# A change to a kernel

A Trainium2 kernel in raw Bass for eight cores. Each change is traced through the code before it is run; then its result is given, and at the end why.

## The inputs

From the reference program:

~~~python
D_MODEL = 1024
BATCH = 16
SEQ = 2048
DEPTH = 2
HEAD_DIM = 64
ROPE_THETA = 10000.0
BLOCK = 128
NORM_EPS = 1e-6
NEG_INF = -1e30
DA_HEADS = D_MODEL // (2 * HEAD_DIM)
DA_QK = DA_HEADS * 2 * HEAD_DIM
DA_V = DA_HEADS * 2 * HEAD_DIM
WINDOW = 128
SW_HEADS = D_MODEL // HEAD_DIM
SW_KV_HEADS = 4
SW_GROUP = SW_HEADS // SW_KV_HEADS
FFN_HIDDEN = ((8 * D_MODEL // 3 + 255) // 256) * 256
N_A = DEPTH // 2
N_B = DEPTH - N_A
def setup_inputs(seed: int = 0) -> dict:
    key = jax.random.key(seed)
    ks = jax.random.split(key, 24)
    f32 = jnp.float32
    def w(k, shape, fan_in):
        return jax.random.normal(k, shape, f32) * (fan_in ** -0.5)
    def gain(k, shape):
        return 1.0 + 0.02 * jax.random.normal(k, shape, f32)
    x = jax.random.normal(ks[0], (BATCH, SEQ, D_MODEL), f32)
    offset = jax.random.randint(ks[1], (BATCH, 1), 0, 4096, dtype=jnp.int32)
    positions = jnp.arange(SEQ, dtype=jnp.int32)[None, :] + offset
    return {
        'x': x,
        'positions': positions,
        'attn_norm': gain(ks[2], (DEPTH, D_MODEL)),
        'ffn_norm': gain(ks[3], (DEPTH, D_MODEL)),
        'w_gate_up': w(ks[4], (DEPTH, D_MODEL, 2 * FFN_HIDDEN), D_MODEL),
        'w_down': w(ks[5], (DEPTH, FFN_HIDDEN, D_MODEL), FFN_HIDDEN),
        'da_w_qkv': w(ks[6], (N_A, D_MODEL, 2 * DA_QK + DA_V), D_MODEL),
        'da_q_norm': gain(ks[7], (N_A, 2, HEAD_DIM)),
        'da_k_norm': gain(ks[8], (N_A, 2, HEAD_DIM)),
        'da_lambda': 0.1 * jax.random.normal(ks[9], (N_A, 4, HEAD_DIM), f32),
        'da_subln': gain(ks[10], (N_A, 2 * HEAD_DIM)),
        'da_w_o': w(ks[11], (N_A, DA_V, D_MODEL), DA_V),
        'kv_norm': gain(ks[12], (D_MODEL,)),
        'w_kv': w(ks[13], (D_MODEL, 2 * SW_KV_HEADS * HEAD_DIM), D_MODEL),
        'k_norm': gain(ks[14], (HEAD_DIM,)),
        'sw_w_q': w(ks[15], (N_B, D_MODEL, SW_HEADS * HEAD_DIM), D_MODEL),
        'sw_q_norm': gain(ks[16], (N_B, HEAD_DIM)),
        'sw_sinks': 0.5 * jax.random.normal(ks[17], (N_B, SW_HEADS), f32),
        'sw_w_o': w(ks[18], (N_B, SW_HEADS * HEAD_DIM, D_MODEL), SW_HEADS * HEAD_DIM),
    }
~~~

## The kernel

This version passes the check below. Parts that the changes do not touch are left out, as marked.

~~~python
import math
from contextlib import ExitStack
import numpy as np
import concourse.bass as bass
import concourse.mybir as mybir
from concourse.bass_utils import run_bass_kernel_spmd
F32 = mybir.dt.float32
BF16 = mybir.dt.bfloat16
I32 = mybir.dt.int32
ALU = mybir.AluOpType
AF = mybir.ActivationFunctionType
AX = mybir.AxisListType
D = 1024
S_LEN = 2048
NSEQ = 2
T = 512
NST = 4
NMT = S_LEN // T
NT = NSEQ * NMT
HID = 2816
NHC = 22
NDN = 11
EPS = 1e-6
NRING = 5
NX = 12
NSTG = 4
LAMBDA_INIT = 0.8 - 0.6 * math.exp(-0.3 * 0)
P_AN0, P_AN1, P_FN0, P_FN1, P_KVN = 0, 8, 16, 24, 32
P_QN0, P_KN0, P_SUB, P_KN1, P_QN1 = 40, 41, 42, 43, 44
P_SINK = 45
P_LAM = 61
P_INVF = 61 + 256
NPC = P_INVF + 1
C_ID, C_MCUR, C_MPREV, C_BONES, C_OMEAN, C_RPERM = 0, 128, 256, 384, 512, 640
NCC = 768
SLABS = ["qk%d" % n for n in range(8)] + ["v0_%d_%d" % (hf, q) for hf in range(2) for q in range(2)]
SLABS += ["wo0_%d" % n for n in range(4)] + ["gu0_%d" % i for i in range(NHC)] + ["dn0_%d" % k for k in range(NDN)]
SLABS += ["k1"] + ["q1_%d" % n for n in range(4)] + ["v1"] + ["wo1_%d" % n for n in range(4)]
SLABS += ["gu1_%d" % i for i in range(NHC)] + ["dn1_%d" % k for k in range(NDN)]
NSLAB = len(SLABS)
SLAB_ID = {s: i for i, s in enumerate(SLABS)}
def layers(s):
    return s < NT, s >= 1
def job_order(s):
    l0, l1 = layers(s)
    a = [(0, j) for j in range(16 if s == 0 else 8)] if l0 else []
    b = [(1, j) for j in range(10)] if l1 else []
    if l0 and l1:
        out = a[:4] + b[:5] + a[4:5] + b[5:8] + a[5:6] + b[8:] + a[6:]
    else:
        out = a + b
    return out, [(2, j) for j in range(8, 16)] if s + 1 < NT else []
NZ = [len(job_order(s)[0]) for s in range(NT + 1)]
JOBS = [job_order(s)[0] + job_order(s)[1] for s in range(NT + 1)]
JB = [sum(len(j) for j in JOBS[:s]) for s in range(NT + 2)]
def job_tile(s, k):
    return s + (0, -1, 1)[JOBS[s][k][0]]
def raw_banks():
    bank, before, held = [], [], {}
    for s in range(NT + 1):
        for k in range(len(JOBS[s])):
            n = JB[s] + k
            b = (0, 1, 2, 4)[n % 4] if k < NZ[s] else n % 2
            bank.append(b)
            before.append(held.get(b))
            held[b] = n
    return bank, before
RAW, RAW_BEFORE = raw_banks()
def n_values(s):
    l0, l1 = layers(s)
    return (4 if l1 else 0) + (8 if l0 else 0)
VB = [sum(n_values(q) for q in range(s)) for s in range(NT + 2)]
def swa_units(mt):
    units = []
    for st in range(NST):
        blks = [(st * 128, st, C_MPREV)] if 4 * mt + st > 0 else []
        blks.append((128 + st * 128, st + 1, C_MCUR))
        for g in range(2):
            for bi, blk in enumerate(blks):
                units.append((st, g, bi == 0, bi == len(blks) - 1) + blk)
    return units
def att_steps(u):
    return [(h, j) for h in range(8) for j in range(4 * (u % NMT) + 4)]
def prob_bases():
    bw, ba, n = [], [], 0
    for s in range(NT + 1):
        l0, l1 = layers(s)
        bw.append(n)
        n += len(swa_units((s - 1) % NMT)) if l1 else 0
        ba.append(n)
        n += len(att_steps(s)) if l0 else 0
    return bw, ba
PBW, PBA = prob_bases()
def norm_order():
    order = [(0, 0)]
    for s in range(NT + 1):
        l0, l1 = layers(s)
        order += [(3, s - 1)] if l1 else []
        if l0:
            order += [(1, s)] + ([(0, s + 1)] if s + 1 < NT else []) + [(2, s)]
    return {k: i for i, k in enumerate(order)}
def mask_counts():
    out, n = [], 0
    for s in range(NT + 1):
        l0, l1 = layers(s)
        for _ in swa_units((s - 1) % NMT) if l1 else []:
            n += 1
            out.append((n, True))
        for h, j in att_steps(s) if l0 else []:
            diag = j >= 4 * (s % NMT)
            n += int(diag)
            out.append((n, diag))
    return out
MASKED = mask_counts()
NORD = norm_order()
COST = {"raw": 0.87, "bon": 0.22, "rot": 0.22, "sS": 0.22, "sAV": 0.48, "S": 0.22, "AV": 0.48, "t1": 0.35, "t0": 0.35, "ss": 0.22,
        "wo1": 0.87, "g1": 0.87, "u1": 0.87, "wo0": 1.73, "dn1": 2.4, "dn0": 2.4, "nm": 0.7, "g0": 1.73, "u0": 1.73}
def cost(it):
    if it[0] == "gap":
        return it[1]
    if it[0] == "vv":
        return 0.87
    return COST.get(it[0], 0.0)
def weave(a, b):
    ta, tb = sum(map(cost, a)) or 1.0, sum(map(cost, b)) or 1.0
    out, i, j, ca, cb = [], 0, 0, 0.0, 0.0
    while i < len(a) or j < len(b):
        if j == len(b) or (i < len(a) and ca / ta <= cb / tb):
            ca += cost(a[i])
            out.append(a[i])
            i += 1
        else:
            cb += cost(b[j])
            out.append(b[j])
            j += 1
    return [it for it in out if it[0] != "gap"]
def norm_items(k, done_with_sums):
    return done_with_sums + [("rst", k)] + [("nm", k, c) for c in range(8)]
def z_items(s):
    l0, l1 = layers(s)
    n = NZ[s]
    vals = ([("vv", 0, st, 0) for st in range(NST)] if l1 else []) + ([("vv", 1, v, hf) for v in range(8) for hf in range(2)] if l0 else [])
    out = []
    chunks = [("nm", 2, c) for c in range(8)]
    if l1 and not l0:
        out += [("ss", 2, 7), ("rst", 2)] + chunks
    for k in range(n + 3):
        if k < n:
            out += [("raw", k, 0), ("raw", k, 1)]
        if 0 <= k - 1 < n:
            out.append(("bon", k - 1))
        if l0 and l1:
            if k == 0:
                out += [("ss", 2, 7), ("rst", 2)]
            if 1 <= k < 4:
                out += chunks[3 * k - 3:3 * k]
        if k >= n and vals:
            out.append(vals.pop(0))
        if 0 <= k - 3 < n:
            out.append(("rot", k - 3))
        if k >= n and vals:
            out.append(vals.pop(0))
    units = []
    if l1:
        nu = len(swa_units((s - 1) % NMT))
        for k in range(nu + 2):
            if k < nu:
                units.append(("sS", k, 0))
            if 0 <= k - 1 < nu:
                units.append(("smk", k - 1))
            if k >= 2:
                units.append(("sAV", k - 2))
            if k < nu:
                units.append(("sS", k, 1))
    return out + weave(units, vals) + ([("halo",)] if l1 else [])
def x_items(s):
    l0, l1 = layers(s)
    att, dense, up = [], [], []
    if l0:
        steps = att_steps(s)
        for k in range(len(steps) + 2):
            if k < len(steps):
                att.append(("S", k, 0))
            if 0 <= k - 1 < len(steps) and steps[k - 1][1] >= 4 * (s % NMT):
                att.append(("mk", k - 1))
            if k >= 2:
                h, j = steps[k - 2]
                if j == 0 and h > 0:
                    att.append(("gap", 0.8))
                att.append(("AV", k - 2))
                if j == 1 and h % 2 == 0 and h > 0:
                    att.append(("tail", h // 2 - 1))
            if k < len(steps):
                att.append(("S", k, 1))
    if l1:
        dense += [("gap", 1.0)] + [("t1", st) for st in range(NST)]
        for o in range(8):
            dense.append(("wo1", o, 0))
            if o > 0:
                dense.append(("ss", 3, o - 1))
            dense += [("wo1", o, 1), ("sq", 3, o)]
        dense += norm_items(3, [("gap", 1.0), ("ss", 3, 7), ("gap", 2.0)])
        for i in range(NHC):
            up += [("g1", i, 0), ("g1", i, 1), ("u1", i, 0), ("u1", i, 1)]
    n = att.index(("S", 18, 0)) if l0 and l1 and s % NMT < NMT - 1 else 0
    return weave(att[:n], dense if n else []) + weave(att[n:], up if n else dense + up)
def y_items(s):
    l0, l1 = layers(s)
    nxt = s + 1 < NT
    a, b = [], []
    if l1:
        for o in range(8):
            b += [("dn1", o, 0), ("dn1", o, 1), ("xo", o)]
            if o < 4 and l0:
                b.append(("xr", 4 + o))
    if l0:
        if not l1:
            a += [("xr", 4 + o) for o in range(4)]
        a += [("gap", 6.0), ("tail", 3), ("gap", 5.0)] + [("t0", st) for st in range(NST)] + [("gap", 1.0)]
        for o in range(8):
            a.append(("wo0", o))
            if o > 0:
                a.append(("ss", 1, o - 1))
            a.append(("sq", 1, o))
        a += [("gap", 1.0)] + norm_items(1, [("ss", 1, 7)]) + [("gap", 1.0)]
        if nxt:
            a[a.index(("t0", 3)) + 1:a.index(("t0", 3)) + 1] = [("pos",)] + [("xs", c) for c in range(4)]
    out = weave(a, b)
    if not l0:
        return out
    early = []
    for i in range(NHC):
        early.append(("g0", i))
        if nxt:
            if i == 0:
                early += [("xl", c) for c in range(4)]
            if i < 6:
                early += [("tab", 3 * i + q) for q in range(3)]
            if 3 <= i < 7:
                early += [("sq", 0, 2 * (i - 3)), ("sq", 0, 2 * (i - 3) + 1)]
        early.append(("u0", i))
        if nxt:
            if 3 <= i < 7:
                early += [("ss", 0, 2 * (i - 3)), ("ss", 0, 2 * (i - 3) + 1)]
            if i == 6:
                early.append(("rst", 0))
            if 7 <= i < 11:
                early += [("nm", 0, 2 * (i - 7)), ("nm", 0, 2 * (i - 7) + 1)]
        if i == 10:
            out += early
            early = []
    late = early
    for o in range(8):
        late.append(("dn0", o, 0))
        if o > 0:
            late.append(("ss", 2, o - 1))
        late += [("dn0", o, 1), ("sq", 2, o)]
    keys = []
    for k in range(NZ[s], len(JOBS[s])):
        keys += [("raw", k, 0), ("raw", k, 1), ("gap", 2.0), ("bon", k), ("gap", 6.0), ("rot", k), ("gap", 1.5)]
    return out + weave(keys, late)
PROLOGUE = [("xl", c) for c in range(4)] + [("xs", c) for c in range(4)] + [("pos",)] + [("tab", k) for k in range(18)]
for _c in range(8):
    PROLOGUE += [("sq", 0, _c), ("ss", 0, _c)]
PROLOGUE += [("cast", 0), ("cast", 1), ("rst", 0)] + [("nm", 0, c) for c in range(8)] + [("cast", n) for n in range(2, NRING)]
ITEMS = [z_items(s) + x_items(s) + y_items(s) for s in range(NT + 1)]
def item_slabs(s, it):
    kind = it[0]
    if kind == "raw":
        l, j = JOBS[s][it[1]]
        if l == 1:
            return [(s, "k1" if j < 2 else "q1_%d" % ((j - 2) // 2))]
        return [(s + l // 2, "qk%d" % (j // 2))]
    if kind == "vv":
        return [(s, "v1" if it[1] == 0 else "v0_%d_%d" % (it[2] // 4, it[3]))]
    if kind in ("wo0", "wo1"):
        return [(s, "%s_%d" % (kind, it[1] // 2))]
    if kind in ("g0", "u0", "g1", "u1"):
        return [(s, "gu%s_%d" % (kind[1], it[1]))]
    if kind in ("dn0", "dn1"):
        b = it[1] * NHC + it[2] * 11
        return [(s, "%s_%d" % (kind, k)) for k in range(b // 16, (b + 10) // 16 + 1)]
    return []
def load_order():
    order = []
    for s in range(NT + 1):
        for it in ITEMS[s]:
            order += [k for k in item_slabs(s, it) if k not in order[-400:]]
    return order
LOADS = load_order()
LOAD_ID = {k: n for n, k in enumerate(LOADS)}
CASTS = [name for s, name in LOADS if s == (0 if name in SLABS[:SLAB_ID["k1"]] else 1)]
CAST_ID = {name: m for m, name in enumerate(CASTS)}
FIRST_L1 = SLAB_ID["k1"]
def is_cast(n):
    s, name = LOADS[n]
    return s == (0 if SLAB_ID[name] < FIRST_L1 else 1)
# ... lines 298 to 300 left out
        for i, it in enumerate(ITEMS[s]):
# ... lines 302 to 311 left out
CAST_AT = cast_places()
SLAB_GAIN = {"k1": P_KVN, "v1": P_KVN}
SLAB_GAIN.update(("q1_%d" % n, P_AN1) for n in range(4))
def build_program():
# ... lines 316 to 318 left out
    dr["x"] = nc.dram_tensor("x", [NT, 128, 8, T], F32, kind="ExternalInput").ap()
    dr["pos"] = nc.dram_tensor("pos", [NSEQ, S_LEN], I32, kind="ExternalInput").ap()
    dr["w"] = nc.dram_tensor("w", [NSLAB, 128, 2048], F32, kind="ExternalInput").ap()
    dr["params"] = nc.dram_tensor("params", [128, NPC], F32, kind="ExternalInput").ap()
    dr["consts"] = nc.dram_tensor("consts", [128, NCC], F32, kind="ExternalInput").ap()
    out_d = nc.dram_tensor("out", [NT, 128, 8, T], F32, kind="ExternalOutput").ap()
    wscr = nc.dram_tensor("wscr", [NSLAB, 128, 2048], BF16).ap()
    def sb(name, shape, dt):
        return es.enter_context(nc.sbuf_tensor(name, shape, dt))
    def sem(name):
        return es.enter_context(nc.semaphore(name))
# ... lines 330 to 340 left out
    PT = [sb("PT%d" % i, [128, 1024], BF16) for i in range(3)]
# ... lines 342 to 348 left out
    t1 = [sb("t1_%d" % i, [128, T], F32) for i in range(2)]
# ... lines 350 to 353 left out
    sqn = [sb("sqn%d" % i, [128, T], BF16) for i in range(2)]
    rn = sb("rn", [128, T], F32)
# ... lines 356 to 360 left out
    prm = sb("prm", [128, NPC], F32)
    epsb = sb("epsb", [128, 1], F32)
# ... lines 363 to 366 left out
    ps = es.enter_context(nc.psum_tensor("ps", [128, 8 * 512], F32))
# ... lines 368 to 379 left out
    p_ss, p_raw, p_bon, p_rot, p_v, p_sc, p_av = sem("p_ss"), sem("p_raw"), sem("p_bon"), sem("p_rot"), sem("p_v"), sem("p_sc"), sem("p_av")
# ... lines 381 to 386 left out
    a_sin, a_sq, a_ln, a_rst, a_qsq, a_qln, a_qrs = sem("a_sin"), sem("a_sq"), sem("a_ln"), sem("a_rst"), sem("a_qsq"), sem("a_qln"), sem("a_qrs")
    a_v, a_p, a_oln, a_ors, a_par, a_cw = sem("a_v"), sem("a_p"), sem("a_oln"), sem("a_ors"), sem("a_par"), sem("a_cw")
# ... lines 389 to 391 left out
    d_h = [sem("d_h%d" % k) for k in range(4)]
# ... lines 393 to 398 left out
    def bank(b, c0=0, n=512):
        return ps[:, b * 512 + c0: b * 512 + c0 + n]
    def cc(off, n=128):
        return cbf[:, off:off + n]
    def slab_view(n, stride):
        return ring[n % NRING][:].rearrange("p (kc n) -> p kc n", n=stride)
    def xc(t, c):
        return xb[:, (8 * t + c) % NX, :]
    def x_loads(t, c):
        return sum(1 for q in range(t + 1) for k in range(8) if (8 * q + k) % NX == (8 * t + c) % NX)
    def x_ready(t, c):
        return x_in[(8 * t + c) % NX], 16 * x_loads(t, c)
    def x_free(t, c):
        n = x_loads(t, c) - 1
        return (x_out[(8 * t + c) % NX], 16 * n) if n else None
# ... lines 414 to 446 left out
    def rot_bank(s, k):
        return 5 + (JB[s] + k) % 2 if k < NZ[s] else 2
    def rope_done(n):
        return (d_rope, (n + 1) // 2), (g_rope, n // 2)
    def rot_free(n):
        return (d_rope, (n + 1) // 2) if n % 2 else (d_t2, n)
    def rope_row(s, k):
        l, j = JOBS[s][k]
        if l == 1:
            return K1T[:, j, 128:640] if j < 2 else q1T[:, j - 2, :]
        tok0 = (job_tile(s, k) % NMT) * T
        return hC[:, j, :] if j < 8 else KT0[:, j - 8, tok0:tok0 + T]
    def halo_count(t):
        return 2 * (t - t // NMT)
    def pe_program(pe):
        arrived = set()
        def weights(s, name):
            n = LOAD_ID[(s, name)]
            if n not in arrived:
                arrived.add(n)
                if is_cast(n):
                    pe.wait_ge(a_cw, CAST_ID[name] + 1)
                    pe.wait_ge(d_cw, CAST_ID[name] + 1)
                else:
                    pe.wait_ge(ring_in[n % NRING], in_value[n])
            return n
        def project(s, name, colo, act, b, kcs=range(8), h_in=None):
            sv = slab_view(weights(s, name), 256)
            for kc in kcs:
                if h_in:
                    pe.wait_ge(h_in[0], h_in[1] + kc + 1)
                mm = pe.matmul(bank(b), lhsT=sv[:, kc, colo:colo + 128], rhs=act[:, kc, :], start=(kc == 0), stop=(kc == 7))
            return mm
        def stats(t, k, c):
            n = 8 * NORD[(k, t)] + c
            pe.wait_ge(a_sq, n + 1)
            b = {0: 2, 1: 4, 2: 7, 3: 7}[k]
            pe.matmul(bank(b), lhsT=cc(C_OMEAN), rhs=sqn[n % 2][:], start=(c == 0), stop=(c == 7)).then_inc(p_ss, 1)
        def raw(s, k, half):
            n = JB[s] + k
            l, j = JOBS[s][k]
            b = RAW[n]
            if half == 0:
                if RAW_BEFORE[n] is not None:
                    pe.wait_ge(d_qn, RAW_BEFORE[n] + 1)
                if k < 4 and s > 0:
                    if b == 4:
                        pe.wait_ge(d_res[0], 16 * s - 1)
                    elif b == 2:
                        pe.wait_ge(*rot_free(JB[s]))
                if k == NZ[s] and s > 0:
                    pe.wait_ge(d_res[1], 16 * s)
                if l != 1 and (k == 0 or k == NZ[s]):
                    pe.wait_ge(d_h[0], 8 * (job_tile(s, k) + 1))
            kcs = range(4 * half, 4 * half + 4)
            if l != 1:
                mm = project(s + l // 2, "qk%d" % (j // 2), (j % 2) * 128, hA, b, kcs)
            elif j < 2:
                mm = project(s, "k1", j * 128, hB, b, kcs, h_in=(d_h[2], 8 * (s - 1)) if j == 0 else None)
            else:
                mm = project(s, "q1_%d" % ((j - 2) // 2), (j % 2) * 128, hB, b, kcs)
            if half:
                mm.then_inc(p_raw, 1)
        def bones(s, k):
            n = JB[s] + k
            pe.wait_ge(a_qsq, n + 1)
            if n >= 1:
                pe.wait_ge(a_qln, n)
            pe.matmul(bank(3), lhsT=cc(C_BONES), rhs=sqj[n % 2][:], start=True, stop=True).then_inc(p_bon, 1)
        def rotate(s, k):
            n = JB[s] + k
            pe.wait_ge(d_qn, n + 1)
            b = rot_bank(s, k)
            if k >= NZ[s]:
                if n >= 1:
                    pe.wait_ge(*rot_free(n))
            elif n >= 2:
                pe.wait_ge(*rot_free(n - 1))
                if k < 2 and b == 5 and s > 0:
                    pe.wait_ge(d_res[0], 16 * s)
            pe.matmul(bank(b), lhsT=cc(C_RPERM), rhs=qnb[n % 3][:], start=True, stop=True).then_inc(p_rot, 1)
        def values(s, l0, i, half):
            v = i + (4 if l0 and s >= 1 else 0)
            b = (7, 0, 1)[v % 3]
            if half == 0:
                if v >= 3:
                    pe.wait_ge(a_v, VB[s] + v - 2)
                elif v > 0:
                    last = max(n for n in range(JB[s], JB[s] + NZ[s]) if RAW[n] == b)
# ... lines 536 to 566 left out
        def window_values(s, ui):
# ... lines 568 to 571 left out
            if ui == 0:
                pe.wait_ge(a_v, VB[s] + 4)
                pe.wait_ge(d_qn, JB[s] + NZ[s])
            for half in range(2):
                for i in range(4):
# ... lines 577 to 584 left out
        def scores(u, k, half):
            mt = u % NMT
            h, j = att_steps(u)[k]
            step = PBA[u] + k
            st0 = max(0, j - 4 * mt)
            N = (NST - st0) * 128
            if k == 0 and half == 0:
                for w in rope_done(JB[u] + NZ[u]):
                    pe.wait_ge(*w)
            if step > 0:
                pe.wait_ge(a_p, 2 * step - 1 + half)
            p0 = 64 * half
            pe.matmul(bank(5 + half, 0, N), lhsT=KT0[p0:p0 + 64, h, j * 128:(j + 1) * 128], rhs=hC[p0:p0 + 64, h, st0 * 128:T],
                      start=True, stop=True, tile_position=(p0, 0)).then_inc(p_sc, 1)
        def attend(u, k):
            mt = u % NMT
            h, j = att_steps(u)[k]
            step = PBA[u] + k
            st0 = max(0, j - 4 * mt)
            pt = PT[step % 3]
            if MASKED[step][1]:
                pe.wait_ge(d_mask, MASKED[step][0])
            elif k + 2 >= len(att_steps(u)):
                pe.wait_ge(a_p, 2 * step + 2)
            if k == 0:
                pe.wait_ge(a_v, VB[u + 1])
                if u == 2:
                    pe.wait_ge(g_init, 5)
                if u > 0:
                    pe.wait_ge(d_ob1, 12 * u)
            for b in range(3):
                if j == 0 and h > 0:
                    pe.wait_ge(d_av, 3 * (8 * u + h - 1) + b + 1)
                groups = [(st, b) for st in range(st0, 3)] if b < 2 else [(3, 0), (3, 1)]
                for st, c in groups:
                    p0 = c * 512 + (st - st0) * 128
                    q = st if b < 2 else c
                    mm = pe.matmul(bank(2 + b, q * 129, 129), lhsT=pt[:, p0:p0 + 128], rhs=V0[:, j, h, 0:129],
                                   start=(j == 0 and q == 0), stop=(j == 4 * mt + st), skip_group_check=True)
            mm.then_inc(p_av, 1)
        def transposes(t, l, st):
            if l == 0:
                pe.wait_ge(d_ob, 8 * t + 8)
                b = 5 + st % 2
            else:
                pe.wait_ge(d_ob1, 12 * t + 3 * st + 3)
                b = st % 2
                if st < 2:
                    pe.wait_ge(a_v, VB[t + 2])
            if st >= 2:
                pe.wait_ge(a_tr[l], 4 * t + st - 1)
# ... lines 636 to 639 left out
        def out_proj(s, l, o, kcs):
            t = s - l
            if o == 0 and kcs[0] == 0:
                pe.wait_ge(a_tr[l], 4 * t + 4)
            if o >= 2 and kcs[0] == 0:
                pe.wait_ge(d_res[l], 16 * t + o - 1)
            mm = project(s, "wo%d_%d" % (l, o // 2), (o % 2) * 128, hB, (2 if l == 0 else 0) + o % 2, kcs)
            if kcs[-1] == 7:
                mm.then_inc(p_wo[l], 1)
        def gate_up0(u, i, up):
            n = NHC * u + i
            if i >= 2:
                if up:
                    pe.wait_ge(d_hid[0], n - 1)
                else:
                    pe.wait_ge(a_sg[0], n - 1)
            elif up and i == 1 and u > 0:
                pe.wait_ge(d_res[1], 16 * u)
            mm = project(u, "gu0_%d" % i, 128 * up, hC, 4 + 2 * (i % 2) + up, h_in=(d_h[1], 8 * u) if i == 0 and not up else None)
            mm.then_inc(p_u[0] if up else p_g[0], 1)
        def gate_up1(s, i, up, half):
            t = s - 1
            q = 2 * i + up
            if half == 0 and q >= 3:
                if (q - 3) % 2:
                    pe.wait_ge(d_hid[1], NHC * t + (q - 3) // 2 + 1)
                else:
                    pe.wait_ge(d_sg1, NHC * t + (q - 3) // 2 + 1)
            mm = project(s, "gu1_%d" % i, 128 * up, hA, (0, 1, 7)[q % 3], range(4 * half, 4 * half + 4),
                         h_in=(d_h[3], 8 * t) if q == 0 else None)
            if half:
                mm.then_inc(p_u[1] if up else p_g[1], 1)
        def down(s, l, o, half):
            t = s - l
# ... lines 674 to 727 left out
        for it in PROLOGUE:
            if it[0] == "ss":
                stats(0, 0, it[2])
        for s in range(NT + 1):
            zs = len(z_items(s))
            for n, it in enumerate(ITEMS[s]):
                if it[0] == "ss":
                    k = it[1]
                    t = {0: s + 1, 1: s, 2: s - 1 if n < zs else s, 3: s - 1}[k]
# ... lines 737 to 739 left out
    def act_program(act):
        def square(t, k, c):
            n = 8 * NORD[(k, t)] + c
            if k == 0:
                if c < 4:
                    act.wait_ge(*x_ready(t, c))
                    src = xc(t, c)
                else:
                    act.wait_ge(st_in[c - 4], 16 * (t + 1))
                    src = stage[:, c - 4, :]
            else:
                l = 0 if k < 3 else 1
                act.wait_ge(d_res[l], 16 * t + (8 if k == 2 else 0) + c + 1)
                src = xc(t, c)
            if n >= 2:
                act.wait_ge(p_ss, n - 1)
            act.activation(out=sqn[n % 2][:], in_=src, func=AF.Square).then_inc(a_sq, 1)
        def recip_root(t, k):
            m = NORD[(k, t)]
            b = {0: 2, 1: 4, 2: 7, 3: 7}[k]
            act.wait_ge(p_ss, 8 * m + 8)
            if k == 0 and t > 0:
                act.wait_ge(d_h[1], 8 * t)
            act.activation(out=rn[:], in_=bank(b), func=AF.Ln, bias=epsb[:, 0:1], scale=1.0).then_inc(a_ln, 1)
            act.wait_ge(a_ln, m + 1)
            act.activation(out=rn[:], in_=rn[:], func=AF.Exp, scale=-0.5).then_inc(a_rst, 1)
        def job_square(n):
            act.wait_ge(p_raw, n + 1)
            act.activation(out=sqj[n % 2][:], in_=bank(RAW[n]), func=AF.Square).then_inc(a_qsq, 1)
        def job_root(n):
            r = rj[n % 2]
            act.wait_ge(p_bon, n + 1)
            if n >= 2:
                act.wait_ge(d_qn, n - 1)
            act.activation(out=r[:], in_=bank(3), func=AF.Ln, bias=epsb[:, 0:1], scale=1.0).then_inc(a_qln, 1)
            act.wait_ge(a_qln, n + 1)
            act.activation(out=r[:], in_=r[:], func=AF.Exp, scale=-0.5).then_inc(a_qrs, 1)
        def values(s, l0, i):
            v = i + (4 if l0 and s >= 1 else 0)
            b = (7, 0, 1)[v % 3]
            act.wait_ge(p_v, VB[s] + v + 1)
            if l0:
                j, hf = 4 * (s % NMT) + i % 4, i // 4
                act.activation(out=V0[:, j, 4 * hf:4 * hf + 4, 0:128], in_=bank(b).rearrange("p (h e) -> p h e", h=4), func=AF.Copy).then_inc(a_v, 1)
            else:
                if i == 0 and (s - 1) % NMT > 0:
                    act.wait_ge(g_halo, halo_count(s - 1))
                act.activation(out=V1[:, 1 + i, :, 0:64], in_=bank(b, 0, 256).rearrange("p (g d) -> p g d", g=4), func=AF.Copy).then_inc(a_v, 1)
        def probs(step, half, N):
            act.wait_ge(p_sc, 2 * step + half + 1)
            if step >= 3 and half == 0:
                act.wait_ge(p_av, step - 2)
            act.activation(out=PT[step % 3][:, 512 * half:512 * half + N], in_=bank(5 + half, 0, N), func=AF.Exp, scale=0.125).then_inc(a_p, 1)
        def tail(u, k):
            n = 4 * u + k
            r = ssq[n % 2]
            act.wait_ge(d_ssq, 2 * n + 2)
            act.activation(out=r[:], in_=r[:], func=AF.Ln, bias=eps128[:, 0:1], scale=1.0).then_inc(a_oln, 1)
            act.wait_ge(a_oln, n + 1)
            act.activation(out=r[:], in_=r[:], func=AF.Exp, scale=-0.5).then_inc(a_ors, 1)
        def transposed(t, l, st):
            act.wait_ge(p_tr[l], 4 * t + st + 1)
            dst = hB[:, :, st * 128:(st + 1) * 128]
            src = bank((5 if l == 0 else 0) + st % 2).bitcast(BF16).rearrange("p (c t) -> p c t", c=8)
            if l == 0:
                act.activation(out=dst, in_=src, func=AF.Copy, scale=subg[:, 0:1]).then_inc(a_tr[0], 1)
            else:
                act.activation(out=dst, in_=src, func=AF.Copy).then_inc(a_tr[1], 1)
        def gate0(u, i):
            n = NHC * u + i
            act.wait_ge(p_g[0], n + 1)
            if i >= 2:
                act.wait_ge(d_hid[0], n - 1)
            act.activation(out=sgb[:, i % 2, :], in_=bank(4 + 2 * (i % 2)), func=AF.Silu).then_inc(a_sg[0], 1)
        def gate1(t, i):
            n = NHC * t + i
            act.wait_ge(p_g[1], n + 1)
            if i >= 2:
                act.wait_ge(d_hid[1], n - 1)
            act.activation(out=gate[i % 2][:], in_=bank((0, 1, 7)[(2 * i) % 3]), func=AF.Tanh, scale=0.5).then_inc(a_sg[1], 1)
        def table(t, k):
            if k == 9 or k == 17:
                act.wait_ge(d_tab, 18 * t + k + 1)
                dst = sinT if k == 9 else cosT
                act.activation(out=dst[t % 2][:], in_=t2[0][:], func=AF.Sin, scale=float(2 * np.pi)).then_inc(a_sin, 1)
        def cast(n):
            m, name = CAST_ID[LOADS[n][1]], LOADS[n][1]
# ... lines 827 to 837 left out
            else:
                act.activation(out=ring[n % NRING][:, 0:1024].rearrange("p (a n) -> p a n", a=2), in_=wst[m % NSTG][:, 0:2, :],
                               func=AF.Copy).then_inc(a_cw, 1)
        act.wait_ge(d_par, 2)
        act.activation(out=lam2[:], in_=lam2[:], func=AF.Exp).then_inc(a_par, 1)
        act.activation(out=esink[:], in_=prm[:, P_SINK:P_SINK + 16], func=AF.Exp).then_inc(a_par, 1)
        act.wait_ge(g_init, 4)
        act.wait_ge(d_par, 5)
        for it in PROLOGUE:
# ... lines 847 to 889 left out
    def dve_program(dve):
        def table(t, k):
# ... lines 892 to 898 left out
            if k == 1:
                dve.tensor_scalar(out=ta[:], in0=ta[:], scalar1=prm[:, P_INVF:P_INVF + 1], scalar2=float(1.0 / (2 * np.pi)),
                                  op0=ALU.mult, op1=ALU.mult).then_inc(d_tab, 1)
                return
            q, i = divmod(k - 2, 8)
            dst = (sinT if q == 0 else cosT)[t % 2]
            if i == 0:
                if q == 1:
# ... lines 907 to 910 left out
            elif i == 2:
                dve.tensor_copy(out=dst[:], in_=ti).then_inc(d_tab, 1)
            elif i == 3 or i == 5:
                dve.tensor_tensor(out=tb[:], in0=tb[:], in1=dst[:], op=ALU.subtract).then_inc(d_tab, 1)
            elif i == 4:
                dve.tensor_single_scalar(out=dst[:], in_=tb[:], scalar=0.5, op=ALU.is_gt).then_inc(d_tab, 1)
            elif i == 6:
                dve.tensor_single_scalar(out=dst[:], in_=tb[:], scalar=-0.5, op=ALU.is_lt).then_inc(d_tab, 1)
            else:
                dve.tensor_tensor(out=tb[:], in0=tb[:], in1=dst[:], op=ALU.add).then_inc(d_tab, 1)
        def norm(t, k, c):
            if c == 0:
                dve.wait_ge(a_rst, NORD[(k, t)] + 1)
            dst = {0: hA, 1: hC, 2: hB, 3: hA}[k]
            src = stage[:, c - 4, :] if k == 0 and c >= 4 else xc(t, c)
            if k == 2:
                dve.tensor_tensor(out=dst[:, c, :], in0=src, in1=rn[:], op=ALU.mult).then_inc(d_h[k], 1)
                return
            gcol = {0: P_AN0, 1: P_FN0, 3: P_FN1}[k]
            dve.scalar_tensor_tensor(out=dst[:, c, :], in0=src, scalar=prm[:, gcol + c:gcol + c + 1], in1=rn[:],
                                     op0=ALU.mult, op1=ALU.mult).then_inc(d_h[k], 1)
        def job_norm(s, k):
            n = JB[s] + k
            l, j = JOBS[s][k]
            gcol = (P_QN0 if j < 8 else P_KN0) if l != 1 else (P_KN1 if j < 2 else P_QN1)
            dve.wait_ge(a_qrs, n + 1)
            if n >= 3:
                dve.wait_ge(p_rot, n - 2)
                dve.wait_ge(g_t1, n - 2)
            dve.scalar_tensor_tensor(out=qnb[n % 3][:], in0=bank(RAW[n]), scalar=prm[:, gcol:gcol + 1], in1=rj[n % 2][:],
                                     op0=ALU.mult, op1=ALU.mult).then_inc(d_qn, 1)
        def job_rope(s, k):
            n = JB[s] + k
            l, j = JOBS[s][k]
            dve.wait_ge(p_rot, n + 1)
            rb = bank(rot_bank(s, k))
            if n % 2 and n >= 2:
                dve.wait_ge(g_rope, n // 2)
            dve.tensor_tensor(out=t2[1][:] if n % 2 else rb, in0=rb, in1=sinT[job_tile(s, k) % 2][:], op=ALU.mult).then_inc(d_t2, 1)
            if n % 2 == 0:
                if l == 1 and j < 2 and (s - 1) % NMT > 0:
                    dve.wait_ge(g_halo, halo_count(s - 1))
                dve.wait_ge(g_t1, n + 1)
                dve.wait_ge(d_t2, n + 1)
                dve.tensor_tensor(out=rope_row(s, k), in0=t1[0][:], in1=rb, op=ALU.add).then_inc(d_rope, 1)
        def window_out(t, st, b):
            n = 12 * t + 3 * st + b
# ... lines 958 to 967 left out
            dve.tensor_tensor(out=dst, in0=ov[:, :, 0:64], in1=dn[:, 0:nh].unsqueeze(2).to_broadcast([128, nh, 64]),
                              op=ALU.mult).then_inc(d_ob1, 1)
        def window_values(s, ui):
            st, g, first, last = swa_units((s - 1) % NMT)[ui][:4]
            if last:
                dve.wait_ge(p_av, PBW[s] + ui + 1)
                if g == 0:
                    window_out(s - 1, st, 0)
                else:
                    window_out(s - 1, st, 1)
                    window_out(s - 1, st, 2)
        def mask(step, moff, nq):
            pt = PT[step % 3][:].rearrange("p (c q n) -> p c q n", c=2, n=128)[:, :, 0:nq, :]
            dve.wait_ge(a_p, 2 * step + 2)
            dve.tensor_tensor(out=pt, in0=pt, in1=cc(moff).unsqueeze(1).unsqueeze(1).to_broadcast([128, 2, nq, 128]),
                              op=ALU.mult).then_inc(d_mask, 1)
        psa = ps[:, 2 * 512:4 * 512].rearrange("p (c n) -> p c n", c=2)[:, :, 0:387].rearrange("p c (s e) -> p c s e", e=129)
        psb = bank(4, 0, 258).rearrange("p (c e) -> p c e", e=129)
        def head_out(u, k):
# ... lines 987 to 997 left out
            dve.tensor_tensor(out=o[:, 0:3, :], in0=psa[:, 0, :, 0:128], in1=r[:, 0, 0:3].unsqueeze(2).to_broadcast([128, 3, 128]),
                              op=ALU.mult).then_inc(d_av, 1)
            if n >= 1:
                dve.wait_ge(d_ssq, n)
            dve.tensor_tensor(out=et[:, 0:3, :], in0=psa[:, 1, :, 0:128], in1=r[:, 1, 0:3].unsqueeze(2).to_broadcast([128, 3, 128]),
                              op=ALU.mult).then_inc(d_av, 1)
            dve.tensor_scalar(out=o[:, 3, :], in0=psb[:, 0, 0:128], scalar1=r[:, 0, 3:4], scalar2=None, op0=ALU.mult).then_inc(d_eo, 1)
            dve.tensor_scalar(out=et[:, 3, :], in0=psb[:, 1, 0:128], scalar1=r[:, 1, 3:4], scalar2=None, op0=ALU.mult).then_inc(d_av, 1)
            dve.wait_ge(d_av, 3 * n + 3)
            dve.wait_ge(d_eo, 2 * n + 1)
            dve.scalar_tensor_tensor(out=o, in0=et, scalar=neglam[:, 0:1], in1=o, op0=ALU.mult, op1=ALU.add).then_inc(d_eo, 1)
            dve.wait_ge(d_eo, 2 * n + 2)
            dve.tensor_tensor(out=et, in0=o, in1=o, op=ALU.mult).then_inc(d_sq, 1)
            dve.wait_ge(d_sq, n + 1)
            if n >= 4:
                dve.wait_ge(d_ob, n - 3)
            dve.tensor_reduce(out=ssq[(n // 2) % 2][:, n % 2, :], in_=et, axis=AX.X, op=ALU.add).then_inc(d_ssq, 1)
        def tail(u, k):
            m = 4 * u + k
            dve.wait_ge(a_ors, m + 1)
            if k == 0 and u > 0:
                dve.wait_ge(p_tr[1], 4 * u)
            for i in range(2):
                n = 2 * m + i
                h = 2 * k + i
                dve.tensor_tensor(out=ob[:, :, h * 128:(h + 1) * 128], in0=eo[n % 3],
                                  in1=ssq[m % 2][:, i, :].unsqueeze(2).to_broadcast([128, 4, 128]), op=ALU.mult).then_inc(d_ob, 1)
        def residual(t, l, part, o):
            if l == 0 and part == 0:
                dve.wait_ge(*x_ready(t, o))
            dve.wait_ge((p_dn if part else p_wo)[l], 8 * t + o + 1)
            b = ((2, 0), (4, 7))[part][l] + (o % 2 if l == 0 or part == 0 else -7 * (o % 2))
            dve.tensor_tensor(out=xc(t, o), in0=xc(t, o), in1=bank(b), op=ALU.add).then_inc(d_res[l], 1)
        def gate1(t, i):
            n = NHC * t + i
            dve.wait_ge(a_sg[1], n + 1)
            dve.scalar_tensor_tensor(out=gate[i % 2][:], in0=gate[i % 2][:], scalar=1.0, in1=bank((0, 1, 7)[(2 * i) % 3]),
                                     op0=ALU.add, op1=ALU.mult).then_inc(d_sg1, 1)
        def up1(t, i):
            n = NHC * t + i
            dve.wait_ge(p_u[1], n + 1)
            dve.wait_ge(d_sg1, n + 1)
            dve.scalar_tensor_tensor(out=hid[:, i, :], in0=gate[i % 2][:], scalar=0.5, in1=bank((0, 1, 7)[(2 * i + 1) % 3]),
                                     op0=ALU.mult, op1=ALU.mult).then_inc(d_hid[1], 1)
        def up0(u, i):
            n = NHC * u + i
            dve.wait_ge(p_u[0], n + 1)
            dve.wait_ge(a_sg[0], n + 1)
            dve.tensor_tensor(out=hid[:, i, :], in0=sgb[:, i % 2, :], in1=bank(5 + 2 * (i % 2)), op=ALU.mult).then_inc(d_hid[0], 1)
        def cast(n):
            m, name = CAST_ID[LOADS[n][1]], LOADS[n][1]
# ... lines 1049 to 1054 left out
            if name in SLAB_GAIN:
                g = SLAB_GAIN[name] + 4
                dve.tensor_tensor(out=dst.rearrange("p (a k n) -> p a k n", a=2, k=2), in0=src.rearrange("p a (k n) -> p a k n", k=2),
                                  in1=prm[:, g:g + 4].rearrange("p (a k) -> p a k", a=2).unsqueeze(3).to_broadcast([128, 2, 2, 256]),
                                  op=ALU.mult).then_inc(d_cw, 1)
            else:
                dve.tensor_copy(out=dst.rearrange("p (a n) -> p a n", a=2), in_=src).then_inc(d_cw, 1)
        lamv = prm[:, P_LAM:P_LAM + 256].rearrange("p (a b d) -> p a b d", a=2, b=2)
        dve.wait_ge(prm_in, 16)
        dve.tensor_tensor(out=lamw, in0=lamv[:, :, 0, :], in1=lamv[:, :, 1, :], op=ALU.mult).then_inc(d_par, 1)
        dve.wait_ge(d_par, 1)
        dve.tensor_reduce(out=lam2[:], in_=lamw, axis=AX.X, op=ALU.add).then_inc(d_par, 1)
# ... lines 1067 to 1070 left out
        dve.tensor_scalar(out=subg[:], in0=prm[:, P_SUB:P_SUB + 1], scalar1=(1.0 - LAMBDA_INIT) * math.sqrt(128.0), scalar2=None,
                          op0=ALU.mult).then_inc(d_par, 1)
        dve.wait_ge(d_par, 4)
        dve.wait_ge(a_par, 2)
        for it in PROLOGUE:
# ... lines 1076 to 1120 left out
    def pool_program(pool):
        def job_cos(s, k):
            n = JB[s] + k
            l, j = JOBS[s][k]
            pool.wait_ge(d_qn, n + 1)
            if n >= 2:
                pool.wait_ge(*((g_rope, n // 2) if n % 2 else (d_rope, n // 2)))
            pool.tensor_tensor(out=t1[n % 2][:], in0=qnb[n % 3][:], in1=cosT[job_tile(s, k) % 2][:], op=ALU.mult).then_inc(g_t1, 1)
        def job_sum(s, k):
            n = JB[s] + k
            if n % 2:
                pool.wait_ge(d_t2, n + 1)
                pool.wait_ge(g_t1, n + 1)
                pool.tensor_tensor(out=rope_row(s, k), in0=t1[1][:], in1=t2[1][:], op=ALU.add).then_inc(g_rope, 1)
        def halo(t):
            if t % NMT < NMT - 1:
                pool.wait_ge(p_av, PBW[t + 1] + len(swa_units(t % NMT)))
                pool.tensor_copy(out=K1T[:, :, 0:128], in_=K1T[:, :, 512:640]).then_inc(g_halo, 1)
                pool.tensor_copy(out=V1[:, 0, :, 0:64], in_=V1[:, 4, :, 0:64]).then_inc(g_halo, 1)
        def x_in_place(t, c):
            if x_free(t, c):
                pool.wait_ge(*x_free(t, c))
            pool.dma_start(out=xc(t, c), in_=dr["x"][t][:, c, :]).then_inc(x_in[(8 * t + c) % NX], 16)
        def x_staged(t, i):
            if t > 0:
                pool.wait_ge(p_tr[0], 4 * t)
            pool.dma_start(out=stage[:, i, :], in_=dr["x"][t][:, 4 + i, :]).then_inc(st_in[i], 16)
        def positions(t):
            if t > 0:
                pool.wait_ge(d_ob, 8 * t)
            q, m = divmod(t, NMT)
            ti = t1[1][:].bitcast(I32)
            pool.dma_start(out=ti, in_=dr["pos"][q:q + 1, m * T:(m + 1) * T].partition_broadcast(128)).then_inc(pos_in, 16)
        def store(t, o):
            pool.wait_ge(d_res[1], 16 * t + 8 + o + 1)
            pool.dma_start(out=out_d[t][:, o, :], in_=xc(t, o)).then_inc(x_out[(8 * t + o) % NX], 16)
        pool.dma_start(out=cbf[:], in_=dr["consts"]).then_inc(cbf_in, 16)
        pool.memset(epsb[:], EPS).then_inc(g_init, 1)
        pool.memset(eps128[:], 128.0 * EPS).then_inc(g_init, 1)
        pool.memset(V0[:, 0:8, :, 128:130], 1.0).then_inc(g_init, 1)
        pool.memset(V1[:, :, :, 64:66], 1.0).then_inc(g_init, 1)
        for it in PROLOGUE:
# ... lines 1163 to 1198 left out
    def sp_program(sp):
        sp.dma_start(out=prm[:], in_=dr["params"]).then_inc(prm_in, 16)
        def stage_weights(m):
            if m < NSLAB:
                if m >= NSTG:
                    sp.wait_ge(a_cw, m - NSTG + 1)
                    sp.wait_ge(d_cw, m - NSTG + 1)
                sp.dma_start(out=wst[m % NSTG], in_=dr["w"][SLAB_ID[CASTS[m]]].rearrange("p (a n) -> p a n", a=4)).then_inc(w_in[m % NSTG], 16)
# ... lines 1207 to 1236 left out
def host_pack(inputs):
    f = np.float32
    prm = np.zeros((128, NPC), f)
    def pc(v):
        return np.ascontiguousarray(np.asarray(v, f).reshape(8, 128).T)
# ... lines 1242 to 1249 left out
    prm[:, P_KN1] = np.tile(np.asarray(inputs["k_norm"], f), 2)
    prm[:, P_QN1] = np.tile(np.asarray(inputs["sw_q_norm"], f)[0], 2)
# ... lines 1252 to 1254 left out
    prm[:, P_INVF] = np.tile(inv, 4)
# ... lines 1256 to 1262 left out
    R = np.zeros((128, 128), f)
# ... lines 1264 to 1272 left out
    def cols(w):
        n = w.shape[1] // 256
        return w.reshape(8, 128, n, 256).transpose(2, 1, 0, 3).reshape(n, 128, 2048)
# ... lines 1276 to 1291 left out
def pack_x(x):
    return np.ascontiguousarray(x.reshape(NT, T, 8, 128).transpose(0, 3, 2, 1))
def unpack_out(o):
    return o.reshape(NT, 128, 8, T).transpose(0, 3, 2, 1).reshape(NSEQ, S_LEN, D)
_PROG = {}
# ... lines 1297 to 1302 left out
    prm, c = host_pack(inputs)
# ... lines 1304 to 1318 left out
~~~

## The check

Each version is built for the chip and then run in the instruction-level simulator with its race detector on. The run must end, and the outputs must be finite and agree with the reference within bounds. A version can fail by a data race, a semaphore race, a deadlock, NaN or inf, wrong values, a read of memory that it has not written, or a refusal by the build. The simulator fills memory that was never written with NaN and refuses most reads of bytes that still belong to an earlier tile. The race detector takes semaphore waits and drains, with what follows from them, as order. Queue order serves between TensorE's matmuls and transposes, except in the row-tile case below; on another engine it does not order a compute instruction's write after an earlier compute instruction's read, whatever the distance. It also counts as data races, when nothing orders them, two engines on one PSUM bank and 32-partition quadrant, reads included; two matmuls from different row tiles of one tiling mode into one bank and quadrant; and two Pool instructions in which different Q7 cores both read or both write the same 16 partitions, the cores being counted from each operand's start partition. A wait on an engine's compute instruction covers its earlier compute instructions. Most reads of SBUF or PSUM bytes last written under another tensor's name are refused, padding included.

## Change 1, to the kernel above

~~~diff
--- before.py
+++ after.py
@@ -46,7 +46,7 @@
     a = [(0, j) for j in range(16 if s == 0 else 8)] if l0 else []
     b = [(1, j) for j in range(10)] if l1 else []
     if l0 and l1:
-        out = a[:4] + b[:5] + a[4:5] + b[5:8] + a[5:6] + b[8:] + a[6:]
+        out = a[:5] + b[:5] + a[5:6] + b[5:8] + a[6:7] + b[8:] + a[7:]
     else:
         out = a + b
     return out, [(2, j) for j in range(8, 16)] if s + 1 < NT else []
@@ -60,12 +60,13 @@
     for s in range(NT + 1):
         for k in range(len(JOBS[s])):
             n = JB[s] + k
-            b = (0, 1, 2, 4)[n % 4] if k < NZ[s] else n % 2
+            b = (0, 1, 4, 2)[k % 4] if k < NZ[s] else n % 2
             bank.append(b)
             before.append(held.get(b))
             held[b] = n
     return bank, before
 RAW, RAW_BEFORE = raw_banks()
+STAT = (2, 1, 7, 7)
 def n_values(s):
     l0, l1 = layers(s)
     return (4 if l1 else 0) + (8 if l0 else 0)
@@ -136,6 +137,8 @@
     return [it for it in out if it[0] != "gap"]
 def norm_items(k, done_with_sums):
     return done_with_sums + [("rst", k)] + [("nm", k, c) for c in range(8)]
+def late_values(s):
+    return [("vv", 1, v, hf) for v in (6, 7) for hf in range(2)] if all(layers(s)) else []
 def z_items(s):
     l0, l1 = layers(s)
     n = NZ[s]
@@ -160,6 +163,8 @@
             out.append(("rot", k - 3))
         if k >= n and vals:
             out.append(vals.pop(0))
+    late = len(late_values(s))
+    out, vals = out + vals[:3], vals[3:len(vals) - late]
     units = []
     if l1:
         nu = len(swa_units((s - 1) % NMT))
@@ -192,14 +197,16 @@
                     att.append(("tail", h // 2 - 1))
             if k < len(steps):
                 att.append(("S", k, 1))
+            if k < 2:
+                att += late_values(s)[2 * k:2 * k + 2]
     if l1:
-        dense += [("gap", 1.0)] + [("t1", st) for st in range(NST)]
+        dense += [("gap", 3.0)] + [("t1", st) for st in range(NST)] + [("gap", 2.0)]
         for o in range(8):
             dense.append(("wo1", o, 0))
             if o > 0:
                 dense.append(("ss", 3, o - 1))
             dense += [("wo1", o, 1), ("sq", 3, o)]
-        dense += norm_items(3, [("gap", 1.0), ("ss", 3, 7), ("gap", 2.0)])
+        dense += norm_items(3, [("gap", 2.5), ("ss", 3, 7), ("gap", 2.0)])
         for i in range(NHC):
             up += [("g1", i, 0), ("g1", i, 1), ("u1", i, 0), ("u1", i, 1)]
     n = att.index(("S", 18, 0)) if l0 and l1 and s % NMT < NMT - 1 else 0
@@ -216,13 +223,13 @@
     if l0:
         if not l1:
             a += [("xr", 4 + o) for o in range(4)]
-        a += [("gap", 6.0), ("tail", 3), ("gap", 5.0)] + [("t0", st) for st in range(NST)] + [("gap", 1.0)]
+        a += [("gap", 6.0), ("tail", 3), ("gap", 5.0)] + [("t0", st) for st in range(NST)] + [("gap", 4.0)]
         for o in range(8):
             a.append(("wo0", o))
             if o > 0:
                 a.append(("ss", 1, o - 1))
             a.append(("sq", 1, o))
-        a += [("gap", 1.0)] + norm_items(1, [("ss", 1, 7)]) + [("gap", 1.0)]
+        a += [("gap", 1.0)] + norm_items(1, [("ss", 1, 7)]) + [("gap", 2.0)]
         if nxt:
             a[a.index(("t0", 3)) + 1:a.index(("t0", 3)) + 1] = [("pos",)] + [("xs", c) for c in range(4)]
     out = weave(a, b)
@@ -236,28 +243,29 @@
                 early += [("xl", c) for c in range(4)]
             if i < 6:
                 early += [("tab", 3 * i + q) for q in range(3)]
-            if 3 <= i < 7:
-                early += [("sq", 0, 2 * (i - 3)), ("sq", 0, 2 * (i - 3) + 1)]
+            if 2 <= i < 6:
+                early += [("sq", 0, 2 * (i - 2)), ("sq", 0, 2 * (i - 2) + 1)]
         early.append(("u0", i))
         if nxt:
-            if 3 <= i < 7:
-                early += [("ss", 0, 2 * (i - 3)), ("ss", 0, 2 * (i - 3) + 1)]
-            if i == 6:
+            if 2 <= i < 6:
+                early += [("ss", 0, 2 * (i - 2)), ("ss", 0, 2 * (i - 2) + 1)]
+            if i == 5:
                 early.append(("rst", 0))
-            if 7 <= i < 11:
-                early += [("nm", 0, 2 * (i - 7)), ("nm", 0, 2 * (i - 7) + 1)]
+            if 6 <= i < 10:
+                early += [("nm", 0, 2 * (i - 6)), ("nm", 0, 2 * (i - 6) + 1)]
         if i == 10:
             out += early
             early = []
     late = early
     for o in range(8):
-        late.append(("dn0", o, 0))
+        late += [("dn0", o, 0), ("dn0", o, 1)]
         if o > 0:
             late.append(("ss", 2, o - 1))
-        late += [("dn0", o, 1), ("sq", 2, o)]
+        late.append(("sq", 2, o))
     keys = []
-    for k in range(NZ[s], len(JOBS[s])):
-        keys += [("raw", k, 0), ("raw", k, 1), ("gap", 2.0), ("bon", k), ("gap", 6.0), ("rot", k), ("gap", 1.5)]
+    for k in range(NZ[s], len(JOBS[s]), 2):
+        keys += [("raw", k, 0), ("raw", k, 1), ("gap", 2.5), ("bon", k), ("raw", k + 1, 0), ("raw", k + 1, 1), ("gap", 2.5), ("bon", k + 1)]
+        keys += [("gap", 4.5), ("rot", k), ("gap", 4.5), ("rot", k + 1), ("gap", 4.5)]
     return out + weave(keys, late)
 PROLOGUE = [("xl", c) for c in range(4)] + [("xs", c) for c in range(4)] + [("pos",)] + [("tab", k) for k in range(18)]
 for _c in range(8):
@@ -480,8 +488,7 @@
         def stats(t, k, c):
             n = 8 * NORD[(k, t)] + c
             pe.wait_ge(a_sq, n + 1)
-            b = {0: 2, 1: 4, 2: 7, 3: 7}[k]
-            pe.matmul(bank(b), lhsT=cc(C_OMEAN), rhs=sqn[n % 2][:], start=(c == 0), stop=(c == 7)).then_inc(p_ss, 1)
+            pe.matmul(bank(STAT[k]), lhsT=cc(C_OMEAN), rhs=sqn[n % 2][:], start=(c == 0), stop=(c == 7)).then_inc(p_ss, 1)
         def raw(s, k, half):
             n = JB[s] + k
             l, j = JOBS[s][k]
@@ -607,7 +614,10 @@
             elif k + 2 >= len(att_steps(u)):
                 pe.wait_ge(a_p, 2 * step + 2)
             if k == 0:
+                pe.wait_ge(a_v, VB[u + 1] - len(late_values(u)) // 2)
+            if (h, j) == (4, 0):
                 pe.wait_ge(a_v, VB[u + 1])
+            if k == 0:
                 if u == 2:
                     pe.wait_ge(g_init, 5)
                 if u > 0:
@@ -756,13 +766,12 @@
             act.activation(out=sqn[n % 2][:], in_=src, func=AF.Square).then_inc(a_sq, 1)
         def recip_root(t, k):
             m = NORD[(k, t)]
-            b = {0: 2, 1: 4, 2: 7, 3: 7}[k]
             act.wait_ge(p_ss, 8 * m + 8)
-            if k == 0 and t > 0:
-                act.wait_ge(d_h[1], 8 * t)
-            act.activation(out=rn[:], in_=bank(b), func=AF.Ln, bias=epsb[:, 0:1], scale=1.0).then_inc(a_ln, 1)
+            if m > 0:
+                act.wait_ge(a_rst, m)
+            act.activation(out=rn[:], in_=bank(STAT[k]), func=AF.Ln, bias=epsb[:, 0:1], scale=1.0).then_inc(a_ln, 1)
             act.wait_ge(a_ln, m + 1)
-            act.activation(out=rn[:], in_=rn[:], func=AF.Exp, scale=-0.5).then_inc(a_rst, 1)
+            act.activation(out=bank(STAT[k]), in_=rn[:], func=AF.Exp, scale=-0.5).then_inc(a_rst, 1)
         def job_square(n):
             act.wait_ge(p_raw, n + 1)
             act.activation(out=sqj[n % 2][:], in_=bank(RAW[n]), func=AF.Square).then_inc(a_qsq, 1)
@@ -924,10 +933,10 @@
             dst = {0: hA, 1: hC, 2: hB, 3: hA}[k]
             src = stage[:, c - 4, :] if k == 0 and c >= 4 else xc(t, c)
             if k == 2:
-                dve.tensor_tensor(out=dst[:, c, :], in0=src, in1=rn[:], op=ALU.mult).then_inc(d_h[k], 1)
+                dve.tensor_tensor(out=dst[:, c, :], in0=src, in1=bank(STAT[k]), op=ALU.mult).then_inc(d_h[k], 1)
                 return
             gcol = {0: P_AN0, 1: P_FN0, 3: P_FN1}[k]
-            dve.scalar_tensor_tensor(out=dst[:, c, :], in0=src, scalar=prm[:, gcol + c:gcol + c + 1], in1=rn[:],
+            dve.scalar_tensor_tensor(out=dst[:, c, :], in0=src, scalar=prm[:, gcol + c:gcol + c + 1], in1=bank(STAT[k]),
                                      op0=ALU.mult, op1=ALU.mult).then_inc(d_h[k], 1)
         def job_norm(s, k):
             n = JB[s] + k
~~~

### Trace

**1. The hunks.**
- `job_order`: five layer-0 jobs now precede the first five layer-1 jobs.
- `raw_banks`: zero-phase jobs take banks `(0, 1, 4, 2)[k % 4]` instead of `(0,1,2,4)[n % 4]`. `STAT = (2, 1, 7, 7)` is new, so kind 1 moves from bank 4 to bank 1.
- `late_values`: for middle stages, the items of layer-0 values 6 and 7 (two halves each) leave `z_items` and enter `x_items` after attention steps 0 and 1.
- `z_items`: three value items are emitted before the units, and the late ones are cut.
- `x_items`: gaps change to 3.0, 2.0 and 2.5.
- `y_items`: gaps change, kind-0 norm work starts one gate index earlier, `dn0` halves become adjacent, and key jobs run in pairs.
- `stats`, `recip_root`, `norm`: the reciprocal root is written into PSUM bank `STAT[k]`, and the norms read it there. The wait on `d_h[1]` goes and a wait on `a_rst` comes.
- `attend`: the first step waits for `VB[u + 1]` less 2, and head 4 waits for all.

**2. Is the PSUM reciprocal root legal, and does `rn` stay ordered?** The Trainium skill's PSUM page lets ScalarE write 4-byte data to PSUM and VectorE read one tensor operand from it. `ps` is F32, and the other tensor, `src`, is in SBUF. The next Ln overwrites `rn` after `act.wait_ge(a_rst, m)`, which covers the Exp that read it. The norms no longer read `rn`, so the dropped `d_h[1]` wait has no reader left to protect. Legal and ordered.

**3. Is bank 2 (kind 0) held until its norms finish?** At stage 0, raw `k == 0` waits `d_h[0] >= 8`, so all eight reads precede the raw job in bank 2 at k=3. Later, the key jobs' rotate uses bank 2. The first key raw waits `d_h[0]` at `8 * (job_tile + 1)` on the same PE queue, so the rotate follows all reads. That wait closes it.

**4. Is bank 1 (kind 1) free when `ss 1` starts?** Its last user is gate/up q=43, since 43 % 3 = 1. It is read by `up1` of i=21. The first `ss 1` waits `a_sq`, whose square waits `d_res[0]`, incremented on the DVE by a residual placed in the y part after `up1`. A wait on that instruction covers earlier DVE ones. The norms' reads finish before `g0`, which takes all of `hC` through `h_in=(d_h[1], 8 * u)`, and key raws in bank 1 come later. The item order on the DVE is left out, but the printed lists place `up1` first.

**5. Is bank 7 (kind 2) still read when the next user writes it?** The next user is value 0 after the jobs. The `k1` job with j=0 waits `h_in=(d_h[2], 8 * (s - 1))` plus kc+1, up to eight, so all norms are done before it on the PE. That covers bank 7.

**6. Raw banks at the start of a stage.** At k=2, bank 4 waits `d_res[0] >= 16 * s - 1`, which is `dn0` o=6, the last use of bank 4. At k=3, bank 2 waits `rot_free(JB[s])`. Both conditions test `b` rather than k, so the swapped table keeps them.

**7. The moved values: does anything on the PE wait for them ahead of their issue?** Two waits name the total. `attend` at k=0 was lowered by `len(late_values(u)) // 2` = 2, and head 4's step lies well after. The other is in `transposes` for layer 1:

`if st < 2: pe.wait_ge(a_v, VB[t + 2])`

With t = s-1 this is `VB[s + 1]`. For s=1, VB[1] = 8 and VB[2] = 8 + 12 = 20. So transposes 0 and 1 wait for all twelve values of stage 1, value 7 included. The question is whether `weave` places `("t1", 0)` after `("vv", 1, 7, 1)`.

**8. Running `weave` at s=1.** Here `s % NMT` is 1, so n = `att.index(("S", 18, 0))` and the call is `weave(att[:n], dense)`.

Cost of `att[:n]`, for k = 0 to 17:
- S items: 36 × 0.22 = 7.92.
- AV items 0 to 15: 16 × 0.48 = 7.68.
- One head gap: 0.8, since mt=1 has eight j per head and step 8 begins head 1.
- Four `vv` items at 0.87: 3.48.
- Total ta = 19.88.

Cost of `dense`:
- 3.0 + 4 × 0.35 + 2.0 = 6.4.
- `wo1`: 16 × 0.87 = 13.92.
- `ss`: 7 × 0.22 = 1.54.
- Norm part: 2.5 + 0.22 + 2.0 + 8 × 0.7 = 10.32.
- Total tb = 32.18.

The trips:
- Both at 0: a is taken, `S 0 0`, ca = 0.22.
- 0.011 > 0: b is taken, the gap, cb = 3.0, ratio 0.0932.
- `S 0 1`: ca = 0.44, ratio 0.022.
- `vv 6, half 0`: ca = 1.31, ratio 0.0659, still at most 0.0932.
- `vv 6, half 1`: ca = 2.18, ratio 0.1097, now greater.
- b is taken: `t1 0`, cb = 3.35, ratio 0.1041, still below 0.1097.
- b is taken: `t1 1`, cb = 3.70, ratio 0.1150.
- Only then come `S 1 0`, `S 1 1` and the two `vv 7` items.

So `t1 0` and `t1 1` stand in front of both halves of value 7 on the PE.

**9. Can `a_v` reach 20 anyway?** `a_v` rises once per finished value, in `values` of the act program, which waits `p_v >= VB[s] + v + 1`. Value 7 is v = 11, so `a_v` = 20 needs `p_v >= 20`. Value 7's matmuls supply that, and they sit on the PE queue behind the wait for 20. At most `a_v` reaches 19. The PE stops at `t1 0`, its later matmuls are never issued, and the other engines stop behind it. The dispatch lines and part of `values` and `transposes` are left out. Nothing printed reorders items, and the wait itself is printed.

**10. Do earlier places stop first?** Stage 0 has no layer 1, so `late_values(0)` is empty and `transposes` for layer 1 is not used. The paired key jobs in its y part use banks 0/1, 3 and 2 in turn. `bones` waits `a_qln >= n`, and `rotate` for k+1 waits `rot_free(n)`, which follows from the rope of job k, issued one rotate earlier. No cycle appears there from the printed lines.

**11. Weighing.** The PSUM move appears guarded by the `d_h` waits. The moved values meet an unaltered wait in `transposes` that asks for a count its own queue has yet to produce. This depends only on the static order, so it holds on every schedule from stage 1. The forecast is a deadlock at the first layer-1 transpose. What remains uncertain is the unseen dispatch.

Verdict before the run: it deadlocks (chance of passing: 5 in 100).

### Result

The version deadlocked.

~~~text
DeadlockException: Deadlock detected!
simulate(): machine quiescent with 5 timeline(s) still parked — deadlock:
  Core 0: ACT waits for PE, PE waits for ACT.
  Core 0: ACT is stuck at I-26739 (EventSemaphore, just before kernel.py:816): p_tr1 (Sem153) is 0 and must be >= 1. PE I-2286 (Matmult, kernel.py:648) would add 1, but comes 8 instructions after I-2278, where PE is stuck; 31 more instructions would add to it.
  Core 0: PE is stuck at I-2278 (EventSemaphore, just before kernel.py:648): a_v (Sem171) is 19 and must be >= 20. ACT I-26753 (Activation, kernel.py:792) would add 1, but comes 14 instructions after I-26739, where ACT is stuck; 76 more instructions would add to it.
  Core 0: SP is stuck at I-42645 (EventSemaphore, just before kernel.py:1215): a_cw (Sem176) is 58 and must be >= 59. ACT I-26756 (Activation, kernel.py:848) would add 1, but comes 17 instructions after I-26739, where ACT is stuck; 33 more instructions would add to it.
  Core 0: PL is stuck at I-41279 (EventSemaphore, just before kernel.py:1165): d_res1 (Sem191) is 0 and must be >= 9. DVE I-34904 (TensorTensor, kernel.py:1039) would add 1, but comes 6 instructions after I-34898, where DVE is stuck; 127 more instructions would add to it.
  Core 0: DVE is stuck at I-34898 (EventSemaphore, just before kernel.py:1070): p_v (Sem149) is 19 and must be >= 20. PE I-2329 (Matmult, kernel.py:548) would add 1, but comes 51 instructions after I-2278, where PE is stuck; 76 more instructions would add to it.
~~~

## Trying a fix

Steps 7 to 9 found it. The message has PE stopped with a_v at 19, 20 wanted, ahead of the layer-1 transpose; ACT, waiting for p_tr1, holds the Activation that would supply 20. Value 7 shares bank 1 with transpose 1, so the wait must stay and the values must be emitted before `dense`.

~~~diff
--- before.py
+++ after.py
@@ -211,5 +211,7 @@
             up += [("g1", i, 0), ("g1", i, 1), ("u1", i, 0), ("u1", i, 1)]
     n = att.index(("S", 18, 0)) if l0 and l1 and s % NMT < NMT - 1 else 0
-    return weave(att[:n], dense if n else []) + weave(att[n:], up if n else dense + up)
+    m = att.index(("vv", 1, 7, 1)) + 1 if l0 and l1 else 0
+    n0 = max(m, n)
+    return att[:m] + weave(att[m:n0], dense if n else []) + weave(att[n0:], up if n else dense + up)
 def y_items(s):
     l0, l1 = layers(s)
~~~

In every middle stage both late values now stand before `t1 0`, whatever the weave costs, so the count of 20 and its later counterparts can be reached. Values 6 and 7 stay behind attention steps 0 and 1, as the change intended, and banks 0 and 1 remain guarded. The new order also moves slab loads and casts, whose placement is left out; a ring wait or a PSUM hazard in later stages, hidden so far, is the remaining risk. Chance of passing: 72 in 100.

The patched version passed the check.

The run confirms that the static order was the fault and that `max(m, n)` also builds where n is 0. The patch cures it, giving up only the weaving of `dense` among the first two attention steps; it was not run on a chip. The forecast's "moves slab loads and casts" is partly false: `LOADS` keeps its order, since values 4 and 5 request the same `v0_1` slabs earlier. Cast places rest on left-out lines.

## Why change 1 failed

The rule is PE queue order: a wait may not stand in front of the work, on the same queue, that its count depends on. It comes from the printed `if st < 2: pe.wait_ge(a_v, VB[t + 2])`, which asks for all values of the stage. In the starting kernel all values stood in `z_items`, ahead of every `x_items` entry, so the same wait was met.

A chip would hang too: the debugging page of the Trainium skill names unsatisfiable semaphore waits as a cause of hangs, and its TensorE page has the queue pull only LDWEIGHTS ahead.

The trace in hindsight. The forecast was right. Steps 7 to 9 decided it: the unaltered `VB[t + 2]` wait, the weave at s=1, and "`a_v` reaches 19", which the message bears out. Recounted, 19.88 and 32.18 stand, and so do the trips.

Step 4 leaves out stage 0, which has no layer-1 gate/up: there value 5 is the last user of bank 1 before `ss 1`, and ACT, which reads it, also issues the square. What the step says of the later stages stands.

The result settles the doubt about the unseen dispatch in steps 9 and 11 as far as `t1` and `vv` order goes; it does not settle the DVE order that step 4 leaves open. The raw jobs and value 0 of stage 1, which steps 5 and 6 treat, come before the stop; the layer-1 gate/up of step 4 was not reached. The patched version keeps those lines and passed.

To carry over. When work is moved from one item list to another that is interleaved by cost, list every wait on the counters that it raises, directly or through another engine, and check that none of them stands, on the queue of the moved work, before work that its count needs.
